# A change to a kernel

A Trainium2 kernel in raw Bass. Each change is traced through the code before it is run; then its result is given, and at the end why.

## The inputs

From the reference program:

~~~python
D_MODEL = 1024
BATCH = 1
SEQ = 256
DEPTH = 2
GRID_W = 64
CTX_LEN = 256
N_EVEN = (DEPTH + 1) // 2
N_ODD = DEPTH // 2
N_MOD = 9
D_FF = 2816
D_POOL = D_MODEL // 4
POOL_WINDOWS = (2, 4, 8, 16)
N_POOL_GROUPS = len(POOL_WINDOWS)
POOL_GROUP_DIM = D_POOL // N_POOL_GROUPS
D_HGRN = D_MODEL - D_POOL
HGRN_HEAD_DIM = 128
N_HGRN_HEADS = D_HGRN // HGRN_HEAD_DIM
HGRN_CHUNK = 64
D_IN_AB = D_POOL + 5 * D_HGRN
D_GMLP = D_MODEL
GMLP_CHUNK = 128
GMLP_GROUP_DIM = 128
N_GMLP_GROUPS = D_GMLP // GMLP_GROUP_DIM
EPS = 1e-6
kernel_name = 'hybrid_pool_hgrn2_gmlp_macaron_dit'
_drawn_inputs = setup_inputs
def setup_inputs(seed: int = 0) -> dict:
    key = jax.random.key(seed)
    ks = jax.random.split(key, 23)
    D = D_MODEL
    def nrm(k, shape, scale):
        return jax.random.normal(k, shape, jnp.float32) * scale
    return {
        'x': nrm(ks[0], (BATCH, SEQ, D), 1.0),
        'c': nrm(ks[1], (BATCH, D), 1.0),
        'ctx': nrm(ks[2], (BATCH, CTX_LEN, D), 1.0),
        'c_ctx': nrm(ks[3], (D,), 1.0),
        'mod_w': nrm(ks[4], (DEPTH, D, N_MOD * D), 0.5 * D ** -0.5),
        'mod_b': nrm(ks[5], (DEPTH, N_MOD * D), 0.02),
        'norm_g': 1.0 + nrm(ks[6], (DEPTH, 3, D), 0.05),
        'ffn_w1': nrm(ks[7], (DEPTH, 2, D, D_FF), D ** -0.5),
        'ffn_w3': nrm(ks[8], (DEPTH, 2, D, D_FF), D ** -0.5),
        'ffn_w2': nrm(ks[9], (DEPTH, 2, D_FF, D), D_FF ** -0.5),
        'ab_w_in': nrm(ks[10], (N_EVEN, D, D_IN_AB), D ** -0.5),
        'pool_w': nrm(ks[11], (N_EVEN, N_POOL_GROUPS, POOL_GROUP_DIM, POOL_GROUP_DIM), POOL_GROUP_DIM ** -0.5),
        'pool_scale': 1.0 + nrm(ks[12], (N_EVEN, D_POOL), 0.05),
        'hgrn_lb': nrm(ks[13], (N_EVEN + 1, 2, D_HGRN), 1.0),
        'hgrn_norm_g': 1.0 + nrm(ks[14], (N_EVEN, D_HGRN), 0.05),
        'ab_w_out': nrm(ks[15], (N_EVEN, D_POOL + D_HGRN, D), (D_POOL + D_HGRN) ** -0.5),
        'gmlp_w_in': nrm(ks[16], (N_ODD, D, 2 * D_GMLP), D ** -0.5),
        'gmlp_ln_g': 1.0 + nrm(ks[17], (N_ODD, D_GMLP), 0.05),
        'gmlp_ln_b': nrm(ks[18], (N_ODD, D_GMLP), 0.02),
        'gmlp_w_s': nrm(ks[19], (N_ODD, N_GMLP_GROUPS, GMLP_CHUNK, GMLP_CHUNK), GMLP_CHUNK ** -0.5),
        'gmlp_b_s': 1.0 + nrm(ks[20], (N_ODD, N_GMLP_GROUPS, GMLP_CHUNK), 0.05),
        'gmlp_w_out': nrm(ks[21], (N_ODD, D_GMLP, D), D_GMLP ** -0.5),
        'final_g': 1.0 + nrm(ks[22], (D,), 0.05),
    }
def setup_inputs(seed=0):
    import zlib
    import numpy as np
    out = dict(_drawn_inputs(seed))
    spreads = {}
    factors = {'ctx': 7.239,
     'c_ctx': 7.534,
     'pool_scale': 8.0,
     'hgrn_lb': 4.617,
     'hgrn_norm_g': 6.335,
     'gmlp_ln_g': 5.536,
     'gmlp_ln_b': 34.142,
     'gmlp_b_s': 5.619}
    for name, (base, spread) in spreads.items():
        noise = np.random.default_rng([zlib.crc32(name.encode()), seed]).standard_normal(out[name].shape)
        drawn = base * np.exp(spread * noise) if base else spread * noise
        out[name] = jnp.asarray(drawn.astype(out[name].dtype))
    for name, factor in factors.items():
        out[name] = (out[name] * factor).astype(out[name].dtype)
    return out
~~~

## The kernel

This version passes the check below. Parts that the changes do not touch are left out, as marked.

~~~python
from contextlib import ExitStack
import numpy as np
import concourse.bass as bass
from concourse import mybir
F32 = mybir.dt.float32
F32R = mybir.dt.float32r
U8 = mybir.dt.uint8
ALU = mybir.AluOpType
ACT = mybir.ActivationFunctionType
AX = mybir.AxisListType
P = 128
D = 1024
KC = D // P
LAT = 256
CTX = 256
BOTH = LAT + CTX
# ... lines 17 to 20 left out
HEADS = 6
DH = 128
# ... lines 23 to 28 left out
GROUPS = 8
EPS = 1e-6
LEVELS = 8
SLOTS = 4
C_NORM, C_FINAL, C_LB, C_HG, C_PS, C_C, C_CC, N_PAR = 0, 48, 56, 80, 86, 88, 96, 104
class Step:
    def __init__(self, kind, layer, pA, pB, pEnd):
        self.kind, self.layer, self.pA, self.pB, self.pEnd = kind, layer, pA, pB, pEnd
# ... lines 37 to 68 left out
def _build(nc, t, stack):
    def sb(name, shape, dt=F32, within=stack):
        return within.enter_context(nc.sbuf_tensor(name, shape, dt))
# ... lines 72 to 74 left out
    w_raw = sb("w_raw", [P, SLOTS, D])
    w_hi = sb("w_hi", [P, SLOTS, D], F32R)
    w_lo = sb("w_lo", [P, SLOTS, D], F32R)
# ... lines 78 to 84 left out
    hm = sb("hm", [P, 2, BOTH])
    ident = sb("ident", [P, P])
# ... lines 87 to 95 left out
    lb_t = sb("lb_t", [P, 4, 2 * HEADS])
    lb = sb("lb", [P, 2 * HEADS])
    one_lb = sb("one_lb", [P, 2 * HEADS])
# ... lines 99 to 119 left out
    Gs = sb("Gs", [P, HEADS, LAT], within=part)
    Os = sb("Os", [P, HEADS, LAT], within=part)
    py = sb("py", [P, POOL_TILES, LAT], within=part)
# ... lines 123 to 132 left out
    Ug = sb("Ug", [P, GROUPS, LAT], within=part)
    Vt = sb("Vt", [P, 2, D], within=part)
    ws = sb("ws", [P, GROUPS, P], within=part)
    wsT = sb("wsT", [P, GROUPS, P], within=part)
# ... lines 137 to 140 left out
    part.close()
    part = ExitStack()
    yT = sb("yT", [P, KC, LAT], within=part)
    yo = sb("yo", [P, 2, D], within=part)
    part.close()
    ps = stack.enter_context(nc.psum_tensor("ps", [P, 8, 512], F32))
    sem = {name: stack.enter_context(nc.semaphore(name)) for name in (
        "consts params xin_full m_first_full0 m_first_full1 pool_w gm_in "
        "raw_full0 raw_full1 raw_full2 raw_full3 hi_done lo_done tile_used "
        "m_full0 m_full1 pool_seq pool_held acc_done mod_red mod_fin first_red "
        "dve act pe_x x_upd sq_done sq_used rms_done rstd_done t_done xhi_done xn_done "
# ... lines 152 to 158 stand in the diff
    def tok(T):
        return slice(0, T)
    def y_at(T, d):
        if T == BOTH:
            return ps[:, 4 + d if d < 4 else d - 4, :]
        return ps[:, 4 + d // 2, LAT * (d % 2):LAT * (d % 2) + LAT]
    def ssq_bank(T):
        return 4 if T == BOTH else 0
    def mod_cols(layer, ctx, m):
        row = 2 if layer else ctx
        return mods[:, row, m * KC:(m + 1) * KC]
    def h_at(buf, T, f):
        return buf[:, f * T:(f + 1) * T] if isinstance(f, int) else buf[:, bass.ds(f * T, T)]
    def ap3(buf, width, offset, *dims):
        return bass.AP(buf, offset, [[width, P], *[list(d) for d in dims]])
    def picked_k(par_, B, lat_only, ctx_only=False):
        n, off = (LAT if lat_only or ctx_only else BOTH), par_ * 2 * BOTH + (LAT if ctx_only else 0)
        return ap3(Kd, 4 * BOTH, off, (2 * B, n // (2 * B)), (BOTH + B, 2), (1, B))
    def picked_q(par_, B):
        return ap3(Qd, 4 * LAT, par_ * 2 * LAT, (2 * B, LAT // (2 * B)), (LAT + B, 2), (1, B))
# ... lines 179 to 197 left out
    def in_pairs(e, p0, n, body):
        done = 0
        if n >= 4:
            with e.Fori(0, n // 2) as i:
                body(i * 2, p0 % 2)
                body(i * 2 + 1, (p0 + 1) % 2)
            done = n // 2 * 2
        for l in range(done, n):
            body(l, (p0 + l) % 2)
    def with_jobs(e, si, first, body, take):
        s, at = STEPS[si], first
        for until, jobs in JOBS_AT[si] + ((s.nf, ()),):
            part_ = lambda l, parity, off=at: body(l + off, parity)
            in_pairs(e, s.pA + at, until - at, part_)
# ... lines 212 to 215 left out
    def _(sp):
        sp.dma_start(ident[:, :], t["ident"]).then_inc(sem["consts"], 16)
        sp.dma_start(masks_in[:, :, :], t["masks"]).then_inc(sem["consts"], 16)
        sp.dma_start(inv_cnt[:, :, :], t["inv_cnt"]).then_inc(sem["consts"], 16)
        sp.dma_start(par_rows[0:N_PAR, :], t["params"]).then_inc(sem["params"], 16)
        sp.dma_start(mb_rows[0:N_MOD * KC, :, :], t["mod_b"].rearrange("l (r c) -> r l c", c=P)).then_inc(sem["params"], 16)
        sp.dma_start(xin[:, 0:2, :], t["x"].rearrange("(n p) d -> p n d", p=P)).then_inc(sem["xin_full"], 16)
        sp.dma_start(xin[:, 2:4, :], t["ctx"].rearrange("(n p) d -> p n d", p=P)).then_inc(sem["xin_full"], 16)
        first = t["mod_w"][0].rearrange("(k p) c -> p k c", p=P)
        for g in range(4):
            half = [sem["m_first_full0"], sem["m_first_full1"]][g % 2]
            if g >= 2:
                sp.wait_ge(sem["first_red"], g - 1)
            sp.dma_start(m_first[:, 4 * (g % 2):4 * (g % 2) + 4, :],
                         first[:, 4 * (g % 2):4 * (g % 2) + 4, (g // 2) * D:(g // 2 + 1) * D]).then_inc(half, 16)
        def load(n, slot, src, free=True):
            if free:
                sp.wait_ge(sem["hi_done"], n - (SLOTS - 1))
                sp.wait_ge(sem["lo_done"], n - (SLOTS - 1))
            dst = w_raw[:, slot, :]
            if len(src.shape) == 3:
                dst = dst.rearrange("p (k c) -> p k c", k=KC)
            sp.dma_start(dst, src).then_inc(raw_full[slot], 16)
        def cols(w, c):
            v = w.rearrange("(k p) c -> p k c", p=P)
            return v[:, :, c * P:(c + 1) * P] if isinstance(c, int) else v[:, :, bass.ds(c * P, P)]
        def rows(w, r):
            return w[r * P:(r + 1) * P, :] if isinstance(r, int) else w[bass.ds(r * P, P), :]
        for s in STEPS:
            if s.kind == "ffn":
                w1, w3, w2 = t["w1"][s.layer, s.j], t["w3"][s.layer, s.j], t["w2"][s.layer, s.j]
                def up(l, parity, skip=0):
                    for j, w in enumerate((w1, w3)):
                        load(2 * (s.pA + skip + l) + j, 2 * parity + j, cols(w, l + (s.f0 + skip)), free=skip or s.pA)
                def down(l, parity):
                    for j in range(2):
                        load(2 * (s.pB + l) + j, 2 * parity + j, rows(w2, l * 2 + (s.f0 + j)))
                if s.pA == 0:
                    up(0, 0)
                    up(1, 1)
                    in_pairs(sp, s.pA + 2, s.nf - 2, lambda l, parity: up(l, parity, 2))
                else:
                    in_pairs(sp, s.pA, s.nf, up)
                in_pairs(sp, s.pB, s.nf // 2, down)
            elif s.kind == "ab":
                tiles = [0, 1]
                q0, v0, f0, b0, g0 = (POOL_TILES + HEADS * i for i in range(5))
                for h in range(HEADS):
                    tiles += [f0 + h, b0 + h, q0 + h, v0 + h]
                tiles += [g0 + h for h in range(HEADS)]
                for i, c in enumerate(tiles):
                    load(2 * s.pA + i, (2 * s.pA + i) % SLOTS, cols(t["ab_w_in"], c))
                    if i == 1:
                        sp.wait_ge(sem["pool_w"], 1)
                        for g in range(4):
                            r = 64 * (g % 2)
                            sp.dma_start(pw[r:r + 64, g // 2, r:r + 64], t["pool_w"][g]).then_inc(sem["pool_w"], 16)
# ... lines 273 to 284 stand in the diff
            sp.wait_ge(sem["yo_done"], n + 1)
            sp.dma_start(t["out"][n * P:(n + 1) * P, :], yo[:, n, :]).then_inc(sem["out_done"], 16)
        sp.wait_ge(sem["out_done"], 32)
    @block.gpsimd
    def _(pool):
        pool.wait_ge(sem["act"], 1)
        def load(w, col, kk, g):
            src = w.rearrange("(k p) c -> p k c", p=P)[:, 2 * kk:2 * kk + 2]
            src = src[:, :, col] if isinstance(col, slice) else src[:, :, bass.ds(col, D)]
            pool.dma_start(m_raw[:, kk % 2, :, :], src).then_inc(m_full[kk % 2], 16)
        def job(w, col, vec, j, slot):
            seq = j * (2 * KC - 2)
            pool.wait_ge(sem["acc_done"], j + 1)
            pool.sem_inc(sem["pool_held"], 1)
            for kk in range(2):
                load(w, col, kk, 0)
            pool.wait_ge(sem["mod_red"], j + 1)
            n = 0
            for k in range(KC):
# ... lines 304 to 306 left out
                src = m_raw[:, (k // 2) % 2, k % 2, :]
                dst = m_acc[:, slot, :] if k == 0 else src
                nc.gpsimd.tensor_scalar(dst, src, silu_c[:, vec * KC + k:vec * KC + k + 1], 0.0,
                                        ALU.mult, ALU.add).then_inc(sem["pool_seq"], 1)
                n += 1
                if k:
                    pool.wait_ge(sem["pool_seq"], seq + n)
                    add = nc.gpsimd.tensor_tensor(m_acc[:, slot, :], m_acc[:, slot, :], src, ALU.add)
                    add.then_inc(sem["pool_seq"] if k < KC - 1 else sem["acc_done"], 1)
                    n += 1
                if k in (1, 3):
                    pool.wait_ge(sem["pool_seq"], seq + n)
                    pool.sem_inc(sem["pool_held"], 1)
                    load(w, col, k // 2 + 2, 0)
# ... lines 321 to 338 left out
        pool.wait_ge(sem["lo_done"], 2 * (s.pA + 1))
        def split(pair):
            for j in range(2):
                slot = 2 * ((s.pA + pair) % 2) + j
                pool.wait_ge(sem["hi_done"], 2 * (s.pA + pair) + j + 1)
# ... lines 344 to 347 left out
        for h in range(HEADS):
# ... lines 349 to 362 left out
    def _(act):
        def split(n, slot):
            act.wait_ge(raw_full[slot], raw_count(n, slot))
            act.wait_ge(sem["tile_used"], n + 1)
            nc.scalar.activation(w_hi[:, slot, :], w_raw[:, slot, :], ACT.Copy).then_inc(sem["hi_done"], 1)
        def split_next(l, p0, parity):
            for j in range(2):
                split((l + (p0 + 1)) * 2 + j, 2 * (1 - parity) + j)
        def publish(u, dst, bias=None):
            act.wait_ge(sem["t_done"], u + 1)
            if bias is None:
                nc.scalar.activation(dst, tbuf[:, u % 3, :], ACT.Copy).then_inc(sem["xhi_done"], 1)
            else:
                nc.scalar.activation(dst, tbuf[:, u % 3, :], ACT.Identity, bias=bias).then_inc(sem["xhi_done"], 1)
        def norm(nrm, ev, T, shifts, u0):
# ... lines 378 to 384 left out
            nc.scalar.activation(rms[:, tok(T)], ps[:, ssq_bank(T), tok(T)], ACT.Sqrt, bias=eps[:, 0:1],
                                 scale=1.0 / D).then_inc(sem["rms_done"], 1)
            if shifts is None:
# ... lines 388 to 396 left out
        for si, s in enumerate(STEPS):
            if s.kind == "ffn":
                if not (si == 1):
                    norm(NRM[si], EV_BEFORE[si], s.T, shift_of(mod_cols, s.layer, 6 * s.j, s.T),
                         U0[si])
                def up(l, parity):
                    split_next(l, s.pA, parity)
                    act.wait_ge(sem["tile_used"], (l + s.pA) * 2 + 1 + SLOTS)
# ... lines 405 to 408 left out
                    nc.scalar.activation(h_at(h_hi, s.T, l), hm[:, qpar(s, parity), tok(s.T)],
                                         ACT.Copy).then_inc(sem["hhi_done"], 1)
                in_pairs(act, s.pA, s.nf, up)
# ... lines 412 to 414 left out
                in_pairs(act, s.pB, n_down, lambda l, parity: split_next(l, s.pB, parity))
            elif s.kind == "ab":
                norm(NRM[si], EV_BEFORE[si], BOTH, shift_of(mod_cols, 0, 3, BOTH), U0[si])
                def split_pair(pair):
                    for j in range(2):
                        split(2 * (s.pA + pair) + j, 2 * ((s.pA + pair) % 2) + j)
                def bank(pair, j):
                    return ps[:, 2 * ((s.pA + pair) % 2) + j, :]
                def projected(pair, j):
                    act.wait_ge(sem["tile_used"], 2 * (s.pA + pair) + SLOTS + 1 + j)
# ... lines 425 to 444 left out
                def gate_sigmoid(g, j):
                    projected(13 + g, j)
                    if g == 0:
                        act.wait_ge(sem[("q_init", "vt_done")[j]], HEADS)
                    else:
                        act.wait_ge(sem["g_done"], 2 * g - 1 + j)
                    nc.scalar.activation(hm[:, j, 0:LAT], bank(13 + g, j)[:, 0:LAT], ACT.Sigmoid).then_inc(sem["g_sig"], 1)
# ... lines 452 to 455 left out
                def output_rms(h):
# ... lines 457 to 459 left out
                    nc.scalar.activation(orms, ps[:, 7, 0:LAT], ACT.Sqrt, bias=eps[:, 0:1], scale=1.0 / DH).then_inc(sem["orms_done"], 1)
# ... lines 461 to 468 left out
                for h in range(HEADS):
# ... lines 470 to 473 left out
                    nc.scalar.activation(hm[:, 0, 0:LAT], bank(qv, 0)[:, 0:LAT], ACT.Sigmoid).then_inc(sem["g_sig"], 1)
                    gathers(h, (1, 2, 3))
                    projected(qv, 1)
                    nc.scalar.activation(hm[:, 1, :], bank(qv, 1), ACT.Copy).then_inc(sem["v_raw"], 1)
# ... lines 478 to 481 left out
                    act.wait_ge(sem["vt_done"], h + 1)
# ... lines 483 to 485 left out
                    for j in range(2):
                        if h < HEADS - 1:
# ... lines 488 to 497 left out
                gate_sigmoid(1, 0)
                gate_sigmoid(1, 1)
                split_pair(16)
                outputs(HEADS - 1)
                gate_sigmoid(2, 0)
                gate_sigmoid(2, 1)
                output_rms(HEADS - 1)
                for c in range(KC):
                    publish(U0[si] + 16 + c, xn_hi[:, c, 0:LAT])
                in_pairs(act, s.pB, 4, lambda l, parity: split_next(l, s.pB, parity))
            else:
# ... lines 509 to 536 stand in the diff
        norm(NRM[7], 7, LAT, None, 0)
    @block.vector
    def _(dve):
        chain = [0]
        def link(ins):
            chain[0] += 1
            ins.then_inc(sem["dve"], 1)
            dve.wait_ge(sem["dve"], chain[0])
        def split(n, slot):
            dve.wait_ge(sem["hi_done"], n + 1)
            nc.vector.tensor_tensor(w_lo[:, slot, :], w_raw[:, slot, :], w_hi[:, slot, :].bitcast(F32),
                                    ALU.subtract).then_inc(sem["lo_done"], 1)
        def split_next(l, p0, parity):
            for j in range(2):
                split((l + (p0 + 1)) * 2 + j, 2 * (1 - parity) + j)
        def slot_read(u):
            if u >= 3:
                dve.wait_ge(sem["xn_done"], u - 2)
        def publish(u, dst_hi, dst_lo, bias=None):
            dve.wait_ge(sem["xhi_done"], u + 1)
            hi = dst_hi.bitcast(F32)
            if bias is None:
                ins = nc.vector.tensor_tensor(dst_lo, tbuf[:, u % 3, :], hi, ALU.subtract)
            else:
                ins = nc.vector.scalar_tensor_tensor(out=dst_lo, in0=tbuf[:, u % 3, :], scalar=bias, in1=hi,
                                                     op0=ALU.add, op1=ALU.subtract)
            ins.then_inc(sem["xn_done"], 1)
        def norm(nrm, T, scales, shifts, u0):
# ... lines 565 to 567 left out
            if scales is None:
                for k in range(KC):
                    nc.vector.scalar_tensor_tensor(out=yT[:, k, :], in0=xT[:, k, 0:LAT], scalar=par[:, C_FINAL + k:C_FINAL + k + 1],
                                                   in1=rstd[:, 0:LAT], op0=ALU.mult, op1=ALU.mult).then_inc(sem["y_done"], 1)
                return
            units = norm_units(T)
            def scaled(u):
                k, c = units[u]
                slot_read(u0 + u)
                nc.vector.scalar_tensor_tensor(out=tbuf[:, (u0 + u) % 3, :], in0=xT[:, k, c * LAT:(c + 1) * LAT],
                                               scalar=scales[c][:, k:k + 1], in1=rstd[:, c * LAT:(c + 1) * LAT],
                                               op0=ALU.mult, op1=ALU.mult).then_inc(sem["t_done"], 1)
# ... lines 580 to 585 left out
        def finish_mod(row, m, src, n=KC):
            layer = 1 if row == 2 else 0
            dst = mods[:, row, m * KC:(m + 1) * KC]
            ins = nc.vector.tensor_tensor(dst, src, mod_b[:, layer, m * KC:(m + 1) * KC], ALU.add)
            if m % 3 == 1:
                link(ins)
                g = C_NORM + (layer * 3 + m // 3) * KC
                ins = nc.vector.scalar_tensor_tensor(out=dst, in0=dst, scalar=1.0, in1=par[:, g:g + KC],
                                                     op0=ALU.add, op1=ALU.mult)
            elif m in (2, 8):
                link(ins)
                ins = nc.vector.tensor_scalar(dst, dst, 0.5, None, ALU.mult)
# ... lines 598 to 605 left out
        def evict(ev, T, tiles, gates):
            dve.wait_ge(sem["tile_used"], tiles + SLOTS)
            for d in range(KC):
                y = y_at(T, d)
                for c in range(T // LAT):
                    cc = slice(c * LAT, (c + 1) * LAT)
                    ins = nc.vector.scalar_tensor_tensor(out=xT[:, d, cc], in0=y if T == LAT else y[:, cc],
                                                         scalar=gates[c][:, d:d + 1], in1=xT[:, d, cc],
                                                         op0=ALU.mult, op1=ALU.add)
# ... lines 615 to 617 left out
        for s_, n_ in ((sem["tile_used"], SLOTS), (sem["gated"], 2), (sem["mod_red"], 2), (sem["acc_done"], 1)):
# ... lines 619 to 634 left out
        link(nc.vector.tensor_tensor(lb_t[:, 2, :], lb_t[:, 0, :], lb_t[:, 1, :], ALU.add))
# ... lines 636 to 646 left out
        for si, s in enumerate(STEPS):
            if s.kind == "ffn":
                m0 = 0 if s.j == 0 else 6
                if si != 1:
                    norm(NRM[si], s.T, shift_of(mod_cols, s.layer, m0 + 1, s.T), shift_of(mod_cols, s.layer, m0, s.T), U0[si])
                def up(l, parity):
                    split_next(l, s.pA, parity)
                    dve.wait_ge(sem["silu_done"], l + (s.q0 + 1))
                    dve.wait_ge(sem["tile_used"], (l + s.pA) * 2 + 2 + SLOTS)
                    dve.wait_ge(sem["lo_done"], (l + s.pA) * 2 + 2)
                    qp = qpar(s, parity)
                    nc.vector.tensor_tensor(hm[:, qp, tok(s.T)], act_s[:, qp, tok(s.T)], ps[:, 2 * parity + 1, tok(s.T)],
                                            ALU.mult).then_inc(sem["gated"], 1)
                    dve.wait_ge(sem["hhi_done"], l + (s.q0 + 1))
                    nc.vector.tensor_tensor(h_at(h_lo, s.T, l), hm[:, qp, tok(s.T)], h_at(h_hi, s.T, l).bitcast(F32),
# ... lines 662 to 666 left out
            elif s.kind == "ab":
# ... lines 668 to 673 left out
                def queries(h):
# ... lines 675 to 680 left out
                    nc.vector.scalar_tensor_tensor(out=Qc[:, 0, :], in0=bank(2 + 2 * h, 0)[:, 0:LAT], scalar=float(DH) ** -0.5,
                                                   in1=hm[:, 0, 0:LAT], op0=ALU.mult, op1=ALU.mult).then_inc(sem["q_read"], 1)
                    dve.wait_ge(sem["f_done"], 2 * h + 2)
                    nc.vector.tensor_tensor(Kc[:, 0, :], Kd[:, hp, 0, 0:LAT], Kd[:, hp, 1, 0:LAT], ALU.add).then_inc(sem["kq0_done"], 1)
# ... lines 685 to 708 left out
                def forget(h, j):
                    hp, c = h % 2, j * HEADS + h
# ... lines 711 to 713 left out
                    link(nc.vector.tensor_scalar(Fg[:, j, :], act_s[:, j, :], one_lb[:, c:c + 1], lb[:, c:c + 1],
                                                 ALU.mult, ALU.add))
                    if j == 0 and h >= 2:
                        dve.wait_ge(sem["kt_done"], h - 1)
                    nc.vector.tensor_scalar(Kd[:, hp, j, :], Fg[:, j, :], -1.0, 1.0, ALU.mult, ALU.add).then_inc(sem["f_done"], 1)
                def gate(g, j):
                    dve.wait_ge(sem["g_sig"], HEADS + 2 * g + j + 1)
                    nc.vector.tensor_tensor(Gs[:, 2 * g + j, :], bank(13 + g, j)[:, 0:LAT], hm[:, j, 0:LAT], ALU.mult).then_inc(sem["g_done"], 1)
                def scores(h, groups):
                    for b in groups:
# ... lines 724 to 730 left out
                        for L in (2 * b, 2 * b + 1):
                            src = ps[:, 4 + i % 2, (L % 2) * 2 * P:(L % 2) * 2 * P + 2 * P].rearrange("p (a b) -> p a b", a=2)
                            if L == 0:
                                ins = nc.vector.tensor_copy(Am[:, :, :], src)
                            else:
                                mask = ap3(masks, LEVELS * P, L * P, (0, 2), (1, P))
                                ins = nc.vector.copy_predicated(Am[:, :, :], mask, src)
# ... lines 738 to 747 left out
                dve.wait_ge(sem["tile_used"], 2 * s.pA + SLOTS + 1)
# ... lines 749 to 754 left out
                for h in range(HEADS):
                    queries(h)
                    updates(h)
                    if h < HEADS - 1:
# ... lines 759 to 764 left out
                    if h < HEADS - 1:
# ... lines 766 to 773 left out
                scaled_output(HEADS - 1)
                dve.wait_ge(sem["tile_used"], 2 * s.pB + SLOTS)
                u0 = U0[si] + 16
                dve.wait_ge(sem["pm_done"], 1)
                dve.wait_ge(sem["g_done"], HEADS)
                dve.wait_ge(sem["o_scaled"], HEADS)
                def mixed(c):
                    slot_read(u0 + c)
                    if c < POOL_TILES:
                        ins = nc.vector.tensor_scalar(tbuf[:, (u0 + c) % 3, :], ps[:, 7, c * LAT:(c + 1) * LAT],
                                                      par[:, C_PS + c:C_PS + c + 1], None, ALU.mult)
                    else:
                        ins = nc.vector.tensor_tensor(tbuf[:, (u0 + c) % 3, :], Os[:, c - 2, :], Gs[:, c - 2, :], ALU.mult)
                    ins.then_inc(sem["t_done"], 1)
                mixed(0)
                for c in range(KC):
                    if c + 1 < KC:
                        mixed(c + 1)
                    publish(u0 + c, xn_hi[:, c, 0:LAT], xn_lo[:, c, 0:LAT])
                dve.wait_ge(sem["lo_done"], 2 * (s.pB + 1))
                in_pairs(dve, s.pB, 4, lambda l, parity: split_next(l, s.pB, parity))
# ... lines 795 to 820 stand in the diff
                for g in range(GROUPS):
                    if g + 1 < GROUPS:
                        gated(g + 1)
                    publish(u0 + g, xn_hi[:, g, 0:LAT], xn_lo[:, g, 0:LAT])
                in_pairs(dve, s.pB, 4, lambda l, parity: split_next(l, s.pB, parity))
                evict(EV[si], LAT, 2 * s.pEnd, [mod_cols(1, 0, 5)])
        norm(NRM[7], LAT, None, None, 0)
        for n in range(2):
            dve.wait_ge(sem["yt_done"], n + 1)
            nc.vector.tensor_copy(yo[:, n, :], ps[:, 1 + 2 * n:3 + 2 * n, :].rearrange("p a b -> p (a b)")).then_inc(sem["yo_done"], 1)
    @block.tensor
    def _(pe):
        def product(out, st_hi, st_lo, mv_hi, mv_lo, start, stop, shared=False):
            nc.tensor.matmul(out, st_lo, mv_hi, start=start, stop=False, skip_group_check=shared)
            nc.tensor.matmul(out, st_hi, mv_lo, start=False, stop=False, skip_group_check=shared)
            return nc.tensor.matmul(out, st_hi, mv_hi, start=False, stop=stop, skip_group_check=shared)
        def tile_ready(n):
            pe.wait_ge(sem["hi_done"], n + 1)
            pe.wait_ge(sem["lo_done"], n + 1)
        def project(n, slot, T, c0=0, xn0=None):
            tile_ready(n)
            for k in range(KC):
                if xn0 is not None:
                    pe.wait_ge(sem["xn_done"], xn0 + (k + 1) * (T // LAT))
                w = slice(k * P, (k + 1) * P)
                last = product(ps[:, slot, 0:T], w_hi[:, slot, w], w_lo[:, slot, w],
                               xn_hi[:, k, 0:T], xn_lo[:, k, 0:T], k == 0, k == KC - 1)
            last.then_inc(sem["tile_used"], 1)
        def project_tokens(n, slot, tiles):
            tile_ready(n)
            for i in range(tiles):
                x = slice(i * P, (i + 1) * P)
                for k in range(KC):
                    w = slice(k * P, (k + 1) * P)
                    last = product(ps[:, slot, x], xn_hi[:, k, x], xn_lo[:, k, x],
                                   w_hi[:, slot, w], w_lo[:, slot, w], k == 0, k == KC - 1)
            last.then_inc(sem["tile_used"], 1)
        def down(n, slot, T, hi, lo, start, stop):
# ... lines 859 to 863 left out
            last.then_inc(sem["tile_used"], 1)
        def norm(nrm, T):
            for d in range(KC):
                pe.wait_ge(sem["sq_done"], 8 * nrm + d + 1)
                mm = nc.tensor.matmul(ps[:, ssq_bank(T), tok(T)], ones[:, :], sq[:, d % 2, tok(T)],
                                      start=(d == 0), stop=(d == KC - 1))
                mm.then_inc(sem["sq_used"], 1)
        def take_jobs(jobs):
            if jobs:
                pe.wait_ge(sem["mod_fin"], jobs[0] + 1)
            for j in jobs:
                pe.wait_ge(sem["acc_done"], j + 2)
                for c in range(KC):
                    mm = nc.tensor.matmul(ps[:, 7, (j % 2) * KC + c:(j % 2) * KC + c + 1], m_acc[:, j % 2, c * P:(c + 1) * P], ones[:, 0:1],
                                          start=True, stop=True)
                mm.then_inc(sem["mod_red"], 1)
# ... lines 880 to 882 left out
        nc.tensor.transpose(ps[:, 0, 0:N_PAR], par_rows[0:N_PAR, :], ident[0:N_PAR, 0:N_PAR])
        R = N_MOD * KC
        for l in range(2):
            mm = nc.tensor.transpose(ps[:, 0, P + l * P:P + l * P + R], mb_rows[0:R, l, :], ident[0:R, 0:R])
        mm.then_inc(sem["pe_x"], 1)
        pe.wait_ge(sem["xin_full"], 32)
        for k in range(KC):
            if k >= 4:
                pe.wait_ge(sem["x_upd"], k - 3)
            for n in range(4):
                mm = nc.tensor.transpose(ps[:, X_BANKS[k % 4], n * P:(n + 1) * P], xin[:, n, k * P:(k + 1) * P], ident[:, :])
            mm.then_inc(sem["pe_x"], 1)
        pe.wait_ge(sem["act"], 1)
        for g in range(4):
            pe.wait_ge([sem["m_first_full0"], sem["m_first_full1"]][g % 2], 16 * (g // 2 + 1))
            for kk in range(4):
                k = 4 * (g % 2) + kk
                for c in range(KC):
                    col = 2 * ((g // 2) * KC + c)
                    mm = nc.tensor.matmul(ps[:, 5, col:col + 2], m_first[:, k, c * P:(c + 1) * P], silu_c[:, k:2 * KC:KC],
                                          start=(g == 0 and kk == 0 and c == 0), stop=(k == KC - 1), skip_group_check=True)
            mm.then_inc(sem["first_red"], 1)
        for si, s in enumerate(STEPS):
            if s.kind == "ffn":
                if si != 1:
                    norm(NRM[si], s.T)
# ... lines 909 to 911 left out
                par0 = s.pA % 2
                project(2 * s.pA, 2 * par0, s.T, xn0=U0[si] if si != 1 else None)
                project(2 * s.pA + 1, 2 * par0 + 1, s.T)
                def up(l, parity):
                    pe.wait_ge(sem["gated"], l + (s.q0 + 1))
                    for j in range(2):
                        project((l + s.pA) * 2 + j, 2 * parity + j, s.T)
                with_jobs(pe, si, 1, up, take_jobs)
                pe.wait_ge(sem["mod_fin"], JOBS_AT[si][-1][1][-1] + 2)
                if s.T == BOTH:
                    pe.wait_ge(sem["gated"], s.q0 + s.nf + 2)
                def add(l, parity, start=False, stop=False, skip=0):
                    for j in range(2):
                        f = (l + skip) * 2 + j
                        pe.wait_ge(sem["hlo_done"], f + (s.q0 + 1))
                        down((l + (s.pB + skip)) * 2 + j, 2 * parity + j, s.T, h_at(h_hi, s.T, f), h_at(h_lo, s.T, f),
                             start and j == 0, stop and j == 1)
                n = s.nf // 2
                add(0, s.pB % 2, start=True)
                in_pairs(pe, s.pB + 1, n - 2, lambda l, parity: add(l, parity, skip=1))
                add(n - 1, (s.pB + n - 1) % 2, stop=True)
            elif s.kind == "ab":
                norm(NRM[si], BOTH)
# ... lines 935 to 937 left out
                pe.wait_ge(sem["xn_done"], U0[si] + 16)
                def banks_free(pair):
                    if pair == 2:
                        pe.wait_ge(sem["pool_in"], 2)
                    elif pair == 15:
                        pe.wait_ge(sem["g_done"], 2)
                    elif pair % 2:
                        pe.wait_ge(sem["sig_done"], pair - 1)
                    elif pair:
                        pe.wait_ge(sem["q_read"], pair // 2 - 1)
                        pe.wait_ge(sem["v_done"], pair // 2 - 1)
                def project_one(pair, j, T):
                    project(2 * (s.pA + pair) + j, 2 * ((s.pA + pair) % 2) + j, T)
                def levels(h, groups):
                    for b in groups:
# ... lines 953 to 958 left out
                        if b < 4:
                            for L in (2 * b, 2 * b + 1):
                                for n in range(2):
                                    at = (L % 2) * 2 * P + n * P
                                    x = slice(n * P, (n + 1) * P)
                                    mm = nc.tensor.matmul(ps[:, 4 + i % 2, at:at + P], Kc[:, L, x], Qc[:, L, x], start=True, stop=True)
                        else:
                            for n in range(2):
                                mm = nc.tensor.matmul(ps[:, 4 + i % 2, n * P:(n + 1) * P], Kc[:, LEVELS, n * P:(n + 1) * P],
                                                      Qc[:, LEVELS, (1 - n) * P:(2 - n) * P], start=True, stop=True)
                        mm.then_inc(sem["lvl_done"], 1)
                def turned_keys(h):
# ... lines 971 to 973 left out
                    for d in range(2):
                        for n in range(2):
                            mm = nc.tensor.transpose(ps[:, 7, (2 * d + n) * P:(2 * d + n + 1) * P],
                                                     Kd[:, h % 2, d, LAT + n * P:LAT + (n + 1) * P], ident[:, :])
                    mm.then_inc(sem["kt_done"], 1)
                def states(h):
                    pe.wait_ge(sem["kt_copied"], h + 1)
                    pe.wait_ge(sem["v_done"], h + 1)
                    for d in range(2):
                        for n in range(2):
                            mm = nc.tensor.matmul(ps[:, 7, d * DH:(d + 1) * DH], kT[:, 2 * d + n, :], Vd[:, h % 2, 2 + n, :],
                                                  start=(n == 0), stop=(n == 1))
                    mm.then_inc(sem["s_done"], 1)
                def outputs(h):
# ... lines 988 to 996 left out
                    for n in range(2):
                        x, y = slice(n * P, (n + 1) * P), slice((1 - n) * P, (2 - n) * P)
                        nc.tensor.matmul(o[:, x], Vd[:, hp, n, :], Am[:, n, :], start=False, stop=False, skip_group_check=True)
                        mm = nc.tensor.matmul(o[:, y], Vd[:, hp, n, :], Ax[:, n, :], start=False, stop=(n == 1), skip_group_check=True)
                    mm.then_inc(sem["o_done"], 1)
# ... lines 1002 to 1007 left out
                for h in range(HEADS):
# ... lines 1009 to 1015 left out
                    for n in range(4):
                        mm = nc.tensor.transpose(ps[:, 2 * ((s.pA + qv) % 2) + 1, n * P:(n + 1) * P], hm[:, 1, n * P:(n + 1) * P], ident[:, :])
                    mm.then_inc(sem["vt_done"], 1)
                    T = BOTH if h < HEADS - 1 else LAT
# ... lines 1020 to 1032 left out
                outputs(HEADS - 1)
# ... lines 1034 to 1036 left out
                output_squares(HEADS - 1)
                pe.wait_ge(sem["orms_done"], HEADS)
                pe.wait_ge(sem["py_done"], 1)
                pe.wait_ge(sem["pool_w"], 1 + 64)
                for c in range(POOL_TILES):
                    mm = nc.tensor.matmul(ps[:, 7, c * LAT:(c + 1) * LAT], pw[:, c, :], py[:, c, :], start=True, stop=True)
                mm.then_inc(sem["pm_done"], 1)
                pe.wait_ge(sem["xn_done"], U0[si] + 16 + KC)
                for c in range(KC):
                    down(2 * s.pB + c, (2 * s.pB + c) % SLOTS, LAT, xn_hi[:, c, 0:LAT], xn_lo[:, c, 0:LAT], c == 0, c == KC - 1)
            else:
                norm(NRM[si], LAT)
                pe.wait_ge(sem["gm_in"], 64)
                for g in range(GROUPS):
# ... lines 1051 to 1077 stand in the diff
            for n in range(2):
                mm = nc.tensor.transpose(ps[:, 1 + 2 * n + k // 4, (k % 4) * P:(k % 4 + 1) * P], yT[:, k, n * P:(n + 1) * P], ident[:, :])
                if k == KC - 1:
                    mm.then_inc(sem["yt_done"], 1)
EV = {0: 1, 1: 2, 2: 3, 3: 4, 4: 5, 5: 6, 6: 7}
EV_BEFORE = {0: 0, 2: 2, 3: 3, 4: 4, 5: 5, 6: 6}
NRM = {0: 0, 2: 1, 3: 2, 4: 3, 5: 4, 6: 5, 7: 6}
U0 = {0: 0, 1: 16, 2: 16, 3: 40, 4: 48, 5: 56, 6: 72}
X_BANKS = (1, 2, 3, 6)
DVE_PARAMS, DVE_LB = 2, 4
AB = 2
def norm_units(T):
    return [(k, c) for k in range(KC) for c in range(T // LAT)]
def shift_of(mod_cols, layer, m, T):
    return [mod_cols(layer, c, m) for c in range(T // LAT)]
def raw_count(n, slot):
    return (n - slot) * (16 // SLOTS) + 16
def qpar(s, parity):
    return parity
def rows_of(xp, c):
    return xp[:, c, :].rearrange("p (r w) -> p r w", r=ROWS)[:, :, PAD:PAD + GRID_W]
def pool_windows(nc, dve, link, xp, xs, py, inv_cnt, sem):
    for c in range(POOL_TILES):
        cur, width = xp[:, c, :], 1
        n = ROWS * RW
        windows = ((2, 4), (8, 16))[c]
        for i in range(4):
            nxt = xs[:, i % 2, 0:n - width]
            link(nc.vector.tensor_tensor(nxt, cur[:, 0:n - width], cur[:, width:n], ALU.add))
# ... lines 1107 to 1109 left out
            if width in windows:
                half = windows.index(width)
                q = slice(64 * half, 64 * half + 64)
                start = PAD - width // 2
                full = bass.AP(xs, (i % 2) * ROWS * RW + start + 64 * half * 2 * ROWS * RW,
                               [[2 * ROWS * RW, 64], [RW, ROWS], [1, GRID_W]])
                cnt = bass.AP(inv_cnt, c * GRID_W + 64 * half * POOL_TILES * GRID_W,
# ... lines 1117 to 1124 left out
def constants():
# ... lines 1126 to 1136 left out
    return {"ident": np.eye(P, dtype=np.float32), "masks": masks, "inv_cnt": inv}
def kernel(x, c, ctx, c_ctx, mod_w, mod_b, norm_g, ffn_w1, ffn_w3, ffn_w2, ab_w_in, pool_w, pool_scale,
           hgrn_lb, hgrn_norm_g, ab_w_out, gmlp_w_in, gmlp_ln_g, gmlp_ln_b, gmlp_w_s, gmlp_b_s,
# ... lines 1140 to 1146 left out
    arrays = dict(
# ... lines 1148 to 1150 left out
        ab_w_out=flat(ab_w_out, D, D), gmlp_w_in=flat(gmlp_w_in, D, 2 * D), gmlp_ln_g=flat(gmlp_ln_g, D),
        gmlp_ln_b=flat(gmlp_ln_b, D), gmlp_w_s=flat(gmlp_w_s, GROUPS, P, P), gmlp_b_s=flat(gmlp_b_s, D),
# ... lines 1153 to 1161 left out
~~~

## The check

Each version is built for the chip and then run in the instruction-level simulator with its race detector on. The run must end, and the outputs must be finite and agree with the reference within bounds. A version can fail by a data race, a semaphore race, a deadlock, NaN or inf, wrong values, a read of memory that it has not written, or a refusal by the build. The simulator fills memory that was never written with NaN and refuses most reads of bytes that still belong to an earlier tile.

## Change 1, to the kernel above

~~~diff
--- before.py
+++ after.py
@@ -152,7 +152,7 @@
         "silu_done gated hhi_done hlo_done "
         "pool_in q_read sig_done f_done v_raw vt_done v_done kq0_done q_init gathered k_upd f_merged q_upd k_final q_final lvl_done cp_done "
         "kt_done kt_copied s_done s_copied o_done o_copied oss_done orms_done o_scaled py_done pm_done g_sig g_done "
-        "u_done ln_a ln_d ws_t wsT_done sv_done y_done yt_done yo_done out_done"
+        "v_gelu v_copied u_done ln_a ln_d ws_t wsT_done sv_done y_done yt_done yo_done out_done"
     ).split()}
     raw_full = [sem["raw_full0"], sem["raw_full1"], sem["raw_full2"], sem["raw_full3"]]
     m_full = [sem["m_full0"], sem["m_full1"]]
@@ -273,12 +273,19 @@
                 for i in range(KC):
                     load(2 * s.pB + i, (2 * s.pB + i) % SLOTS, rows(t["ab_w_out"], i))
             else:
+                def columns(l, parity, off=0):
+                    for j in range(2):
+                        c = l * 2 + (j + KC) if off == 0 else l * 2 + j
+                        load(2 * (s.pA + off + l) + j, 2 * parity + j, cols(t["gmlp_w_in"], c))
+                for l in range(2):
+                    columns(l, (s.pA + l) % 2)
                 sp.wait_ge(sem["tile_used"], 2 * s.pA + SLOTS)
                 sp.dma_start(ws[:, :, :], t["gmlp_w_s"].rearrange("g p q -> p g q")).then_inc(sem["gm_in"], 16)
                 for dst, src in ((ln_g, t["gmlp_ln_g"]), (ln_b, t["gmlp_ln_b"]), (bs, t["gmlp_b_s"])):
                     sp.dma_start(dst[:, :], src[None, :].to_broadcast((P, D))).then_inc(sem["gm_in"], 16)
-                in_pairs(sp, s.pA, 8, lambda l, parity: [
-                    load(2 * (s.pA + l) + j, 2 * parity + j, cols(t["gmlp_w_in"], l * 2 + j)) for j in range(2)])
+                for l in range(2, 4):
+                    columns(l, (s.pA + l) % 2)
+                in_pairs(sp, s.pA + 4, 4, lambda l, parity: columns(l, parity, 4))
                 in_pairs(sp, s.pB, 4, lambda l, parity: [
                     load(2 * (s.pB + l) + j, 2 * parity + j, rows(t["gmlp_w_out"], l * 2 + j)) for j in range(2)])
         for n in range(2):
@@ -509,28 +516,27 @@
                 norm(NRM[si], EV_BEFORE[si], LAT, shift_of(mod_cols, 1, 3, LAT), U0[si])
                 act.wait_ge(sem["ws_t"], 1)
                 nc.scalar.activation(wsT[:, :, :], ps[:, 6:8, :].rearrange("p a (g q) -> p (a g) q", q=P), ACT.Copy).then_inc(sem["wsT_done"], 1)
-                def value_in(l, parity, dst):
-                    split_next(l, s.pA if dst is Ug else s.pA + 4, parity)
-                    for j in range(2):
-                        n = (l + (s.pA if dst is Ug else s.pA + 4)) * 2 + (j + 1 + SLOTS)
-                        act.wait_ge(sem["tile_used"], n)
-                        src = ps[:, 2 * parity + j, 0:LAT]
-                        g = l * 2 + j
-                        if dst is Ug:
-                            out = dst[:, g, :] if isinstance(g, int) else dst[:, bass.ds(g, 1), :]
-                            src = src if isinstance(g, int) else src.rearrange("p (a b) -> p a b", a=1)
-                            nc.scalar.activation(out, src, ACT.Gelu_apprx_tanh).then_inc(sem["u_done"], 1)
-                        else:
-                            out = dst[:, :, g * P:(g + 1) * P] if isinstance(g, int) else dst[:, :, bass.ds(g * P, P)]
-                            nc.scalar.activation(out, src.rearrange("p (a b) -> p a b", a=2), ACT.Gelu_apprx_tanh).then_inc(sem["u_done"], 1)
-                in_pairs(act, s.pA, 4, lambda l, parity: value_in(l, parity, Ug))
-                in_pairs(act, s.pA + 4, 4, lambda l, parity: value_in(l, parity, Vt))
-                for n in range(2):
+                def gelu(l, j):
+                    act.wait_ge(sem["tile_used"], 2 * (s.pA + l) + (j + 1 + SLOTS))
+                    if l < 4:
+                        if l:
+                            act.wait_ge(sem["vt_done"], HEADS + 2 * (l - 1) + j + 1)
+                        dst, done = hm[:, j, 0:LAT], sem["v_gelu"]
+                    else:
+                        dst, done = Ug[:, 2 * (l - 4) + j, :], sem["u_done"]
+                    nc.scalar.activation(dst, ps[:, 2 * ((s.pA + l) % 2) + j, 0:LAT], ACT.Gelu_apprx_tanh).then_inc(done, 1)
+                def ln_squares(n):
                     act.wait_ge(sem["ln_d"], 3 * n + 2)
                     nc.scalar.activation(ps[:, 4:6, :].rearrange("p a b -> p (a b)"), Vt[:, n, :], ACT.Square,
                                          accum_out=stat[:, 2:3]).then_inc(sem["ln_a"], 1)
                     act.wait_ge(sem["ln_a"], 2 * n + 1)
                     nc.scalar.activation(stat[:, 3:4], stat[:, 2:3], ACT.Sqrt, bias=eps[:, 0:1], scale=1.0 / D).then_inc(sem["ln_a"], 1)
+                for l in range(8):
+                    split_next(l, s.pA, (s.pA + l) % 2)
+                    gelu(l, 0)
+                    gelu(l, 1)
+                    if l in (4, 5):
+                        ln_squares(l - 4)
                 for g in range(GROUPS):
                     publish(U0[si] + 8 + g, xn_hi[:, g, 0:LAT])
                 in_pairs(act, s.pB, 4, lambda l, parity: split_next(l, s.pB, parity))
@@ -795,26 +801,43 @@
                 evict(EV[si], LAT, 2 * s.pEnd, [mod_cols(0, 0, 5)])
             else:
                 norm(NRM[si], LAT, [mod_cols(1, 0, 4)], [mod_cols(1, 0, 3)], U0[si])
-                in_pairs(dve, s.pA, 8, lambda l, parity: split_next(l, s.pA, parity))
-                dve.wait_ge(sem["u_done"], 16)
-                dve.wait_ge(sem["gm_in"], 64)
-                for n in range(2):
+                def turned(l):
+                    for j in range(2):
+                        dve.wait_ge(sem["vt_done"], HEADS + 2 * l + j + 1)
+                        g = 2 * l + j
+                        nc.vector.tensor_copy(Vt[:, :, g * P:(g + 1) * P],
+                                              ps[:, 2 * ((s.pA + l) % 2) + j, 0:LAT].rearrange("p (a b) -> p a b", a=2)).then_inc(sem["v_copied"], 1)
+                def centred(n):
                     link(nc.vector.tensor_reduce(stat[:, 0:1], Vt[:, n, :], AX.X, ALU.add))
                     nc.vector.tensor_scalar(stat[:, 1:2], stat[:, 0:1], -1.0 / D, None, ALU.mult).then_inc(sem["ln_d"], 1)
                     dve.wait_ge(sem["ln_d"], 3 * n + 1)
                     nc.vector.tensor_scalar(Vt[:, n, :], Vt[:, n, :], stat[:, 1:2], None, ALU.add).then_inc(sem["ln_d"], 1)
+                def normalised(n):
                     dve.wait_ge(sem["ln_a"], 2 * n + 2)
                     link(nc.vector.reciprocal(stat[:, 4:5], stat[:, 3:4]))
                     link(nc.vector.scalar_tensor_tensor(out=Vt[:, n, :], in0=Vt[:, n, :], scalar=stat[:, 4:5], in1=ln_g[:, :],
                                                         op0=ALU.mult, op1=ALU.mult))
                     nc.vector.tensor_tensor(Vt[:, n, :], Vt[:, n, :], ln_b[:, :], ALU.add).then_inc(sem["ln_d"], 1)
+                for l in range(8):
+                    split_next(l, s.pA, (s.pA + l) % 2)
+                    if 1 <= l <= 4:
+                        turned(l - 1)
+                    if l == 4:
+                        dve.wait_ge(sem["v_copied"], 8)
+                        dve.wait_ge(sem["gm_in"], 64)
+                        centred(0)
+                    if l == 5:
+                        normalised(0)
+                        centred(1)
+                    if l == 6:
+                        normalised(1)
                 u0 = U0[si] + 8
                 def gated(g):
                     dve.wait_ge(sem["sv_done"], g + 1)
                     slot_read(u0 + g)
                     bias = ap3(bs, D, g * P, (0, 2), (1, P))
                     link(nc.vector.tensor_tensor(sv[:, g % 2, :].rearrange("p (a b) -> p a b", a=2),
-                                                 ps[:, 4 + g % 2, 0:LAT].rearrange("p (a b) -> p a b", a=2), bias, ALU.add))
+                                                 ps[:, g % 4, 0:LAT].rearrange("p (a b) -> p a b", a=2), bias, ALU.add))
                     nc.vector.tensor_tensor(tbuf[:, (u0 + g) % 3, :], sv[:, g % 2, :], Ug[:, g, :], ALU.mult).then_inc(sem["t_done"], 1)
                 dve.wait_ge(sem["tile_used"], 2 * s.pB + SLOTS)
                 gated(0)
@@ -1051,27 +1074,39 @@
                     mm = nc.tensor.transpose(ps[:, 6 + g // 4, (g % 4) * P:(g % 4 + 1) * P], ws[:, g, :], ident[:, :])
                 mm.then_inc(sem["ws_t"], 1)
                 pe.wait_ge(sem["xn_done"], U0[si] + 8)
-                for p in range(8):
-                    par_ = (s.pA + p) % 2
+                def turn(l):
                     for j in range(2):
-                        if p >= 2:
-                            pe.wait_ge(sem["u_done"], 2 * (p - 2) + j + 1)
-                        if p < 4:
-                            project(2 * (s.pA + p) + j, 2 * par_ + j, LAT)
-                        else:
-                            project_tokens(2 * (s.pA + p) + j, 2 * par_ + j, 2)
+                        pe.wait_ge(sem["v_gelu"], 2 * l + j + 1)
+                        for n in range(2):
+                            mm = nc.tensor.transpose(ps[:, 2 * ((s.pA + l) % 2) + j, n * P:(n + 1) * P], hm[:, j, n * P:(n + 1) * P], ident[:, :])
+                        mm.then_inc(sem["vt_done"], 1)
+                for l in range(8):
+                    for j in range(2):
+                        if 2 <= l < 6:
+                            pe.wait_ge(sem["v_copied"], 2 * (l - 2) + j + 1)
+                        elif l >= 6:
+                            pe.wait_ge(sem["u_done"], 2 * (l - 6) + j + 1)
+                        project(2 * (s.pA + l) + j, 2 * ((s.pA + l) % 2) + j, LAT)
+                    if 1 <= l <= 4:
+                        turn(l - 1)
+                def spatial(g):
+                    if g < 4:
+                        pe.wait_ge(sem["u_done"], 8)
+                    else:
+                        pe.wait_ge(sem["t_done"], U0[si] + 8 + g - 3)
+                    for n in range(2):
+                        mm = nc.tensor.matmul(ps[:, g % 4, n * P:(n + 1) * P], Vt[:, n, g * P:(g + 1) * P], wsT[:, g, :],
+                                              start=True, stop=True)
+                    mm.then_inc(sem["sv_done"], 1)
                 pe.wait_ge(sem["wsT_done"], 1)
                 pe.wait_ge(sem["ln_d"], 6)
-                for g in range(GROUPS):
-                    if g >= 2:
-                        pe.wait_ge(sem["t_done"], U0[si] + 8 + g - 1)
-                    for n in range(2):
-                        mm = nc.tensor.matmul(ps[:, 4 + g % 2, n * P:(n + 1) * P], Vt[:, n, g * P:(g + 1) * P], wsT[:, g, :],
-                                              start=True, stop=True)
-                    mm.then_inc(sem["sv_done"], 1)
-                pe.wait_ge(sem["xn_done"], U0[si] + 16)
+                for g in range(4):
+                    spatial(g)
                 for c in range(KC):
+                    pe.wait_ge(sem["xn_done"], U0[si] + 8 + c + 1)
                     down(2 * s.pB + c, (2 * s.pB + c) % SLOTS, LAT, xn_hi[:, c, 0:LAT], xn_lo[:, c, 0:LAT], c == 0, c == KC - 1)
+                    if c < 4:
+                        spatial(c + 4)
         norm(NRM[7], LAT)
         for k in range(KC):
             pe.wait_ge(sem["y_done"], k + 1)
~~~

### Trace

1. Hunks in order.
- Semaphores: `v_gelu` and `v_copied` are added.
- SP: value columns (`c` from KC up) are loaded first as pairs 0-3, then the gate columns as pairs 4-7. The `ws`, `ln_g`, `ln_b`, `bs` loads now sit after two pairs.
- ACT: `value_in` becomes `gelu(l, j)`. Pairs 0-3 go to `hm[:, j]` and pairs 4-7 to `Ug`. `ln_squares(0)` and `ln_squares(1)` follow l = 4 and 5.
- DVE: `turned` copies PSUM to `Vt`. `centred` and `normalised` are interleaved with splits at l = 4, 5, 6. `gated` reads bank `g % 4`.
- PE: `turn` transposes `hm` into the pair's banks. `spatial` uses banks 0-3. Spatial groups 4-7 are placed between `down` calls 0-3.

2. SP order. With four slots, `load(n)` waits hi_done and lo_done >= n-3. For n = 2pA+3 that is 2pA, met by splits of the preceding step, because `split_next(l, p0)` splits pair p0+l+1. The `ws` load then waits `tile_used >= 2*s.pA + SLOTS`, meaning every earlier tile is consumed. Loads of pair 2 need tile 2pA split, already done by the last `split_next` before this step. In the loop, `columns(l, parity, 4)` gives n = 2(pA+4+l)+j and c = 2l+j, so the gate columns are 0-7 and the values 8-15. SP neither blocks nor misroutes a weight.

3. Does the new use of `hm` collide with old readers? `gelu(0, 0)` waits tile_used for tile 2pA. PE reached that tile only after the previous FFN's `down`, which waited `hlo_done`, whose increment follows the DVE read of `hm`. For l = 1, j = 0 the wait is vt_done >= HEADS+1. The ab step contributed exactly HEADS increments, one per head, so this is `turn(0)` with j = 0, the reader being replaced. For l = 3, j = 1 it is HEADS+6, which is `turn(2)` with j = 1. The buffer reuse is ordered.

4. Banks over the eight projections. Pair l owns banks 2*((pA+l)%2)+j.
- l = 0, 1: no new wait. PE first waits xn_done U0+8, which follows the norm's reads.
- PE l = 1 ends with `turn(0)`. It waits v_gelu 1 and 2, so ACT has read those banks, and vt_done rises.
- DVE l = 1 copies them, v_copied 1 and 2. PE l = 2 waits v_copied 1, 2 before writing the same banks.
- l = 5 waits 7, 8, which are `turned(3)` at DVE l = 4.
- l = 6 waits u_done 1, 2 (pair 4), and l = 7 waits 3, 4 (pair 5).
Each overwrite follows the last read, with no same-bank overlap of two engines.

5. Can the split order block these projections? PE l = 4 needs pair 4, split by ACT and DVE at their l = 3. DVE's `turned(3)` needs PE's `turn(3)`, at the end of PE l = 4, which needs `gelu(3, j)`, which needs `turn(2)` from PE l = 3. PE l = 5 needs pair 5, split at l = 4 before `turned(3)`. ACT l = 4 then stands in `ln_squares(0)` at ln_d 2, supplied by DVE's `centred(0)` in its l = 4. DVE l = 5 waits for hi of pair 6, issued by ACT after that. The chain advances through l = 7, where pair pA+8 = pB is split.

6. Layout of `Vt`. A projection leaves channels on partitions and tokens on the free axis. Two 128x128 transposes put tokens on partitions. The copy views 256 columns as (2, 128) into `Vt[:, :, g*P:(g+1)*P]`, token tile then channel, which matches `spatial`'s `Vt[:, n, g*P:...]`. PSUM read by DVE and SBUF written is legal, and the operands are fp32.

7. Statistics. ln_d increments run 1, 2 (`centred(0)`), 3 (`normalised(0)`), 4, 5 (`centred(1)`), 6. The waits 3n+1 and 3n+2 ask for 1, 2 and 4, 5. `stat[:, 3:4]` is rewritten by ACT after ln_d 5, which comes after the linked reciprocal of n = 0. `stat[:, 2:3]` is rewritten after DVE had seen ln_a 2. The square output goes to banks 4 and 5, which no projection touches, and PE's ln_d 6 wait precedes `down`. These scalars are safe.

8. Spatial banks. `spatial(0..3)` wait u_done 8, so all gelu reads of banks 0-3 are over. `spatial(4)` waits t_done u0+1, after `gated(0)` read bank 0; `spatial(7)` waits u0+4, after `gated(3)`. `down` accumulates in banks 4-7 by `y_at(LAT, d)`, so the interleaved matmuls do not disturb its bits. The Trainium skill's PSUM page limits the clearing by a first matmul to its own bank, which agrees.

9. Does the interleaved tail make progress? On PE the order is now down(0), spatial(4), down(1), spatial(5), down(2), spatial(6), down(3), spatial(7). `down(2*s.pB + c, ...)` takes weight tile 2pB+c from slot (2pB+c)%4, so down(2) takes tile 2pB+2, of pair pB+1.
Who splits pair pB+1? The last trip before the tail, `split_next(7, s.pA, ...)`, splits tiles (7+pA+1)*2+j = 2pB and 2pB+1 only. Tile 2pB+2 is split by `split_next(0, s.pB, ...)` in the `in_pairs` with `s.pB`. On ACT that stands after `for g in range(GROUPS): publish(...)`, and on DVE after the loop of `gated(g + 1)` and `publish`.

10. Following the counts. DVE does gated(0), gated(1), publish(0), gated(2), publish(1), and so on. PE passes down(0) on publish(0), issues spatial(4), passes down(1) on publish(1), issues spatial(5), so sv_done reaches 6. DVE runs gated(5) and publish(4), then gated(6) waits sv_done >= 7. ACT publishes unit 5 and then waits t_done for unit 6. PE at down(2) has xn_done u0+3, but needs hi_done and lo_done >= 2pB+3. hi_done stands at 2pB+2, since ACT is still in its publish loop, and lo_done also at 2pB+2. `spatial(6)`, which would raise sv_done to 7, is behind down(2) on the in-order queue. PE waits on ACT and DVE, DVE on PE, ACT on DVE.

11. Could something else supply the split? The printed gpsimd splitting uses `s.pA` with heads, the ab step's shape, and its interior is left out. In this step DVE's `split_next` covers every pair, so no second source of lo_done fits the cumulative counts. hi_done is raised for these tiles by ACT's `split`, and ACT is stuck too. The first lines of `down` are left out, but its argument `n` serves only for `tile_ready(n)` as in `project`; without that wait the passing kernel would read slots unguarded. The removed block waited xn_done U0+16 after all eight spatial products, so every published unit, and then the splits, could finish before the third `down`.

12. Weighing. Steps 2-8 yield no earlier fault: banks, `hm`, `stat` and layout hold. The cycle at down(2) against spatial(6) does not depend on timing, since each queue issues in order. The forecast is a hang in the gMLP step, with PE waiting for the split of tile 2pB+2.

Verdict before the run: it deadlocks (chance of passing: 3 in 100).

### Result

The version deadlocked.

~~~text
DeadlockException: Deadlock detected!
simulate(): machine quiescent with 7 timeline(s) still parked — deadlock:
  Core 0: PE waits for ACT, ACT waits for DVE, DVE waits for PE.
  The program has branches, so an instruction said to be still to come may never run.
  Core 0: PE is stuck at I-11136 (EventSemaphore, just before kernel.py:857): hi_done (Sem111) is 256 and must be >= 257. ACT I-3263 (Activation, kernel.py:374) would add 1, but comes 6 instructions after I-3241, where ACT is stuck; 11 more instructions would add to it.
  Core 0: ACT is stuck at I-3241 (Activation, kernel.py:381): t_done (Sem130) is 70 and must be >= 71. DVE I-5403 (TensorTensor, kernel.py:841) would add 1, but comes 2 instructions after I-5400, where DVE is stuck; 9 more instructions would add to it.
  Core 0: DVE is stuck at I-5400 (EventSemaphore, just before kernel.py:839): sv_done (Sem174) is 6 and must be >= 7. PE I-11163 (Matmult, kernel.py:1098) would add 1, but comes 26 instructions after I-11136, where PE is stuck; 1 more instruction would add to it.
  Core 0: PL is stuck at I-12114 (EventSemaphore, just after kernel.py:321): barrier_Pool_Activation_PE_DVE_SP_gather (Sem96) is 0 and must be >= 4. SP I-12111 (Drain, just after kernel.py:293) would add 1, but comes 54 instructions after I-848, where SP is stuck; 3 more instructions would add to it.
  ... the rest is left out
~~~

## Trying a fix

Steps 9 and 10 found it: PE at `down(2)` wants `hi_done` 257, ACT wants `t_done` 71, DVE wants `sv_done` 7 from `spatial(6)`, queued behind. The repair must issue every `spatial` before `down(2)`; PE's order alone needs changing.

~~~diff
--- before.py
+++ after.py
@@ -1106,6 +1106,7 @@
                     pe.wait_ge(sem["xn_done"], U0[si] + 8 + c + 1)
                     down(2 * s.pB + c, (2 * s.pB + c) % SLOTS, LAT, xn_hi[:, c, 0:LAT], xn_lo[:, c, 0:LAT], c == 0, c == KC - 1)
-                    if c < 4:
-                        spatial(c + 4)
+                    if c < 2:
+                        spatial(2 * c + 4)
+                        spatial(2 * c + 5)
         norm(NRM[7], LAT)
         for k in range(KC):
~~~

`down(0)` and `down(1)` use the pair already split. `spatial(7)` needs only `gated(3)`, whose product comes from `spatial(3)`, so `sv_done` reaches 8 before `down(2)`. ACT and DVE can then finish publishing and split the next pair. Bank reuse keeps its `t_done` waits, and `down` stays in banks 4-7. The remaining risk is a later fault hidden by the hang; the next norm's write of bank 0 follows `gated(4)` through `xn_done`. Chance of passing: 91 in 100.

The patched version passed the check.

The pass confirms that issuing `spatial(6)` and `spatial(7)` before `down(2)` cures the fault in the simulator; the patched version was not run on a chip. It gives up the interleaving of spatial products with `down(2)` and `down(3)`. "must issue every `spatial` before `down(2)`" is too strong: running `split_next(0, s.pB, ...)` after the second publish on ACT and DVE would also break the cycle, by the code.

## Why change 1 failed

The rule comes from the code and the message: on an in-order queue, an increment placed behind a wait comes only after that wait is met; where the wait itself needs that increment, through other engines, neither ever happens. Before the change all eight spatial products preceded the first `down`, so every publish and then the splits could finish.

A chip would likely hang as well (not run): the waits are unsatisfiable on any schedule, and the Trainium skill's page "Debugging Trainium Hangs" lists such waits as a cause.

The trace in hindsight. The forecast of the hang was right, and steps 9 and 10 decided it. Step 10's lo_done value is not in the message, but follows from the DVE loop.

Step 11 inferred the tile wait inside `down`, whose first lines are left out; the stop on hi_done settles it. Its doubt about a second source of splits is settled for hi_done, since the message finds the next increment in ACT's stuck queue. Step 3 relied on where `hlo_done` is raised, which is also left out. Step 8 and the try take the banks of `down` from `y_at`; the body of `down` is left out, but `evict` reads the sums there. The patched version's pass is consistent with both.

To carry over. When work on an in-order queue is reordered, trace the increments that each wait needs back through the other engines, and check that none of them depends on an increment that stands behind the wait on its own queue. Here the wait was for a tile's split, and the increment behind it was that of a spatial product.
